# A change to a kernel

A Trainium2 kernel in Tile. Each change is traced through the code before it is run; then its result is given, and at the end why.

## The inputs

From the reference program:

~~~python
D_MODEL = 2048
BATCH = 1
SEQ = 512
DEPTH = 1
CHUNK = 64
D_MIX = D_MODEL
D_LRU = D_MIX // 2
D_POOL = D_MIX - D_LRU
LRU_HEADS = 16
LRU_HEAD_DIM = D_LRU // LRU_HEADS
CONV_WIDTH = 4
LRU_C = 8.0
POOL_WINDOWS = (2, 4, 8, 16)
POOL_GROUPS = len(POOL_WINDOWS)
POOL_GROUP_DIM = D_POOL // POOL_GROUPS
D_FF = ((8 * D_MODEL + 3 * 256 - 1) // (3 * 256)) * 256
N_MOD = 6
EPS = 1e-6
kernel_name = "hybrid_rglru_pool_swiglu_adaln"
_drawn_inputs = setup_inputs
def setup_inputs(seed: int = 0) -> dict:
    key = jax.random.key(seed)
    ks = jax.random.split(key, 24)
    f32 = jnp.float32
    nrm = lambda k, shape, s: jax.random.normal(k, shape, f32) * s
    a0 = jax.random.uniform(ks[12], (DEPTH, D_LRU), f32, 0.9, 0.999)
    s0 = a0 ** (1.0 / LRU_C)
    lam = jnp.log(s0) - jnp.log1p(-s0)
    return {
        "x": nrm(ks[0], (BATCH, SEQ, D_MODEL), 1.0),
        "c": nrm(ks[1], (BATCH, D_MODEL), 1.0),
        "w_ada": nrm(ks[2], (DEPTH, D_MODEL, N_MOD * D_MODEL), 0.5 * D_MODEL ** -0.5),
        "b_ada": nrm(ks[3], (DEPTH, N_MOD * D_MODEL), 0.02),
        "g_norm_mix": 1.0 + nrm(ks[4], (DEPTH, D_MODEL), 0.05),
        "w_in": nrm(ks[5], (DEPTH, D_MODEL, 2 * D_LRU + D_POOL), D_MODEL ** -0.5),
        "w_conv": nrm(ks[6], (DEPTH, CONV_WIDTH, D_LRU), CONV_WIDTH ** -0.5),
        "b_conv": nrm(ks[7], (DEPTH, D_LRU), 0.02),
        "w_rg_a": nrm(ks[8], (DEPTH, LRU_HEADS, LRU_HEAD_DIM, LRU_HEAD_DIM), LRU_HEAD_DIM ** -0.5),
        "b_rg_a": nrm(ks[9], (DEPTH, D_LRU), 0.02),
        "w_rg_i": nrm(ks[10], (DEPTH, LRU_HEADS, LRU_HEAD_DIM, LRU_HEAD_DIM), LRU_HEAD_DIM ** -0.5),
        "b_rg_i": nrm(ks[11], (DEPTH, D_LRU), 0.02),
        "lru_lambda": lam,
        "w_pool": nrm(ks[13], (DEPTH, POOL_GROUPS, POOL_GROUP_DIM, POOL_GROUP_DIM), POOL_GROUP_DIM ** -0.5),
        "ls_pool": 1.0 + nrm(ks[14], (DEPTH, POOL_GROUPS, POOL_GROUP_DIM), 0.1),
        "w_out": nrm(ks[15], (DEPTH, D_MIX, D_MODEL), D_MIX ** -0.5),
        "g_norm_ffn": 1.0 + nrm(ks[16], (DEPTH, D_MODEL), 0.05),
        "w_ffn_gate": nrm(ks[17], (DEPTH, D_MODEL, D_FF), D_MODEL ** -0.5),
        "w_ffn_up": nrm(ks[18], (DEPTH, D_MODEL, D_FF), D_MODEL ** -0.5),
        "w_ffn_down": nrm(ks[19], (DEPTH, D_FF, D_MODEL), D_FF ** -0.5),
        "g_norm_final": 1.0 + nrm(ks[20], (D_MODEL,), 0.05),
    }
def setup_inputs(seed=0):
    import zlib
    import numpy as np
    out = dict(_drawn_inputs(seed))
    spreads = {}
    factors = {'g_norm_mix': 3.609,
     'b_conv': 4.122,
     'b_rg_a': 25.373,
     'b_rg_i': 8.0,
     'ls_pool': 2.951,
     'g_norm_ffn': 3.991}
    for name, (base, spread) in spreads.items():
        noise = np.random.default_rng([zlib.crc32(name.encode()), seed]).standard_normal(out[name].shape)
        drawn = base * np.exp(spread * noise) if base else spread * noise
        out[name] = __import__('jax').numpy.asarray(drawn.astype(out[name].dtype))
    for name, factor in factors.items():
        out[name] = (out[name] * factor).astype(out[name].dtype)
    return out
~~~

## The kernel

This version passes the check below.

~~~python
from collections import deque
from contextlib import ExitStack
import concourse.bass as bass
import concourse.tile as tile
from concourse import mybir
from concourse._compat import with_exitstack
from concourse.masks import make_identity
F32 = mybir.dt.float32
F32R = mybir.dt.float32r
I32 = mybir.dt.int32
AF = mybir.ActivationFunctionType
ALU = mybir.AluOpType
P = 128
D = 2048
T = 512
NT = T // P
KD = D // P
DL = D // 2
NL = DL // P
HD = 64
DFF = 5632
KF = DFF // P
CW = 4
EPS = 1e-6
WINDOWS = (2, 4, 8, 16)
PADW = 16
GELU_C0 = 0.7978845608028654
GELU_C1 = GELU_C0 * 0.044715
ADA_CHUNKS = (1, 1, 2, 2, 2, 2, 2, 2, 2)
GROUP_ENDS = (1, 2, 4, 6, 10, 16)
LOOKAHEAD = 2
RATE_A = 0.5
HELD = 6
EARLY = 0.65
RATE_B = 2.0
RATE_C = 2.6
RATE_D = 1.5
FFN_BLOCKS = (6, 6, 6, 6, 6, 6, 6, 2)
@with_exitstack
def hybrid_trunk(ctx: ExitStack, tc: tile.TileContext, a: dict, out: bass.AP):
    nc = tc.nc
    ctx.enter_context(nc.allow_non_contiguous_dma(reason="parameter rows"))
    const = ctx.enter_context(tc.tile_pool(name="const", bufs=1))
    pool = ctx.enter_context(tc.tile_pool(name="pool", bufs=1))
    psum = ctx.enter_context(tc.tile_pool(name="psum", bufs=1, space=bass.MemoryType.PSUM))
    ctx.enter_context(tc.manual_schedule())
    ids = iter(range(1 << 20))
    def blk(dt=F32):
        return pool.tile([P, PADW + T], dt, tag="blk", bufs=70, name=f"b{next(ids)}")[:, 0:T]
    def padded():
        return pool.tile([P, PADW + T], F32, tag="blk", bufs=70, name=f"b{next(ids)}")
    def stage(tag, bufs, n0, n1, dt=F32):
        t = pool.tile([P, 1024], dt, tag=tag, bufs=bufs, name=f"{tag}{next(ids)}")
        return t[:, 0:n0 * n1].rearrange("p (a b) -> p a b", a=n0)
    def mmps():
        return psum.tile([P, 512], F32, tag="mm", bufs=8, name=f"mm{next(ids)}")
    def load(src, n0, n1):
        t = stage("raw", 6, n0, n1)
        nc.sync.dma_start(out=t, in_=src)
        return t
    def split_into(src, hi, lo):
        nc.scalar.activation(out=hi, in_=src, func=AF.Copy)
        nc.vector.tensor_tensor(out=lo, in0=src, in1=hi.bitcast(F32), op=ALU.subtract)
    def weights(src, n0, n1):
        raw = load(src, n0, n1)
        hi = stage("hi", 4, n0, n1, F32R)
        lo = stage("lo", 4, n0, n1, F32R)
        split_into(raw, hi, lo)
        return hi, lo
    def mm3(ps, l, r, start, stop):
        nc.tensor.matmul(ps, l[0], r[0], start=start, stop=False)
        nc.tensor.matmul(ps, l[0], r[1], start=False, stop=False)
        nc.tensor.matmul(ps, l[1], r[0], start=False, stop=stop)
    def split_new(src):
        hi, lo = blk(F32R), blk(F32R)
        split_into(src, hi, lo)
        return hi, lo
    ident = const.tile([P, P], F32, name="ident")
    make_identity(nc, ident)
    ones = const.tile([P, P], F32, name="ones")
    nc.vector.memset(ones, 1.0)
    ones_r = const.tile([P, P], F32R, name="ones_r")
    nc.vector.tensor_copy(out=ones_r, in_=ones)
    rows_c = const.tile([16, P], F32, name="rows_c")
    nc.scalar.dma_start(out=rows_c, in_=a["c"][0].rearrange("(r p) -> r p", p=P))
    rows_b = const.tile([72, P], F32, name="rows_b")
    nc.gpsimd.dma_start(out=rows_b[0:32, :], in_=a["w_conv"][0].rearrange("i (r p) -> (i r) p", p=P))
    nc.gpsimd.dma_start(out=rows_b[32:40, :], in_=a["b_conv"][0].rearrange("(r p) -> r p", p=P))
    nc.gpsimd.dma_start(out=rows_b[40:48, :], in_=a["b_rg_a"][0].rearrange("(r p) -> r p", p=P))
    nc.gpsimd.dma_start(out=rows_b[48:56, :], in_=a["b_rg_i"][0].rearrange("(r p) -> r p", p=P))
    nc.gpsimd.dma_start(out=rows_b[56:64, :], in_=a["lru_lambda"][0].rearrange("(r p) -> r p", p=P))
    nc.gpsimd.dma_start(out=rows_b[64:72, :], in_=a["ls_pool"][0].rearrange("g (r p) -> (g r) p", p=P))
    rows_a = const.tile([96, P], F32, name="rows_a")
    b_ada = a["b_ada"][0].rearrange("(r p) -> r p", p=P)
    nc.gpsimd.dma_start(out=rows_a[0:32, :], in_=b_ada[0:32, :])
    nc.gpsimd.dma_start(out=rows_a[32:64, :], in_=b_ada[48:80, :])
    nc.gpsimd.dma_start(out=rows_a[64:80, :], in_=a["g_norm_mix"][0].rearrange("(r p) -> r p", p=P))
    nc.gpsimd.dma_start(out=rows_a[80:96, :], in_=a["g_norm_ffn"][0].rearrange("(r p) -> r p", p=P))
    c_act = const.tile([P, KD], F32, name="c_act")
    tp = mmps()
    nc.tensor.transpose(out=tp[:, 0:16], in_=rows_c, identity=ident[0:16, 0:16])
    nc.scalar.activation(out=c_act, in_=tp[:, 0:16], func=AF.Silu)
    cols_a = const.tile([P, 96], F32, name="cols_a")
    cols_b = const.tile([P, 72], F32, name="cols_b")
    def param_columns(rows, cols, n):
        tp = mmps()
        nc.tensor.transpose(out=tp[:, 0:n], in_=rows, identity=ident[0:n, 0:n])
        nc.vector.tensor_copy(out=cols, in_=tp[:, 0:n])
    def rstd_from(ss, n):
        def col(tag):
            return const.tile([P, NT], F32, tag="rs_" + tag, bufs=4, name=f"rs{tag}{next(ids)}")[:, 0:n]
        v, s, r, q, r2 = (col(x) for x in "vsrqo")
        nc.vector.reduce_sum(out=v, in_=ss, axis=mybir.AxisListType.X)
        nc.vector.tensor_scalar(out=v, in0=v, scalar1=1.0 / D, scalar2=EPS, op0=ALU.mult, op1=ALU.add)
        nc.scalar.activation(out=s, in_=v, func=AF.Sqrt)
        nc.vector.reciprocal(out=r, in_=s)
        nc.vector.tensor_tensor(out=q, in0=r, in1=r, op=ALU.mult)
        nc.vector.tensor_tensor(out=q, in0=q, in1=v, op=ALU.mult)
        nc.vector.tensor_scalar(out=q, in0=q, scalar1=-0.5, scalar2=1.5, op0=ALU.mult, op1=ALU.add)
        nc.vector.tensor_tensor(out=r2, in0=q, in1=r, op=ALU.mult)
        return r2
    x2 = a["x"][0]
    xs = [[None] * 4 for _ in range(NT)]
    ss1 = const.tile([P, NT, 4], F32, name="ss1")
    for t in range(NT):
        for q in range(4):
            xt = blk()
            nc.sync.dma_start(out=xt, in_=x2[t * P:(t + 1) * P, q * 512:(q + 1) * 512])
            xs[t][q] = xt
            junk = blk()
            nc.scalar.activation(out=junk, in_=xt, func=AF.Square, accum_out=ss1[:, t, q:q + 1])
    rstd1 = rstd_from(ss1, NT)
    def scale_x(q):
        for t in range(NT):
            nc.vector.tensor_scalar(out=xs[t][q], in0=xs[t][q], scalar1=rstd1[:, t:t + 1], scalar2=None, op0=ALU.mult)
    w_ada = a["w_ada"][0].rearrange("(ko p) (s n) -> p ko s n", p=P, s=6)
    sh = [const.tile([P, KD], F32, name=f"sh{i}") for i in range(2)]
    gs = [const.tile([P, KD], F32, name=f"gs{i}") for i in range(2)]
    def ada_fma(acc, w, k):
        col = c_act[:, k:k + 1]
        acc = acc[k % 2]
        if k < 2:
            nc.vector.tensor_scalar(out=acc, in0=w, scalar1=col, scalar2=None, op0=ALU.mult)
        else:
            nc.vector.scalar_tensor_tensor(out=acc, in0=w, scalar=col, in1=acc, op0=ALU.mult, op1=ALU.add)
    def ada_columns(which, k0, nk, delay=0):
        ncols = nk * P
        acc = [blk()[:, 0:2 * ncols] for _ in range(2)]
        nko = 512 // ncols
        for ko in range(0, KD, nko):
            w = stage("raw", 6, nko, 2 * ncols)
            for i in range(2):
                nc.sync.dma_start(out=w[:, :, i * ncols:(i + 1) * ncols],
                                  in_=w_ada[:, ko:ko + nko, 3 * which + i, k0 * P:k0 * P + ncols])
            for i in range(nko):
                ada_fma(acc, w[:, i, :], ko + i)
            yield
        for _ in range(delay):
            yield
        ps = mmps()
        for j in range(2 * nk):
            for i in range(2):
                nc.tensor.matmul(ps[:, j:j + 1], acc[i][:, j * P:(j + 1) * P], ones[:, 0:1], start=i == 0, stop=i == 1)
        b0 = which * 32
        g = gs[which][:, k0:k0 + nk]
        nc.vector.tensor_tensor(out=g, in0=ps[:, nk:2 * nk], in1=cols_a[:, b0 + 16 + k0:b0 + 16 + k0 + nk], op=ALU.add)
        gn = cols_a[:, 64 + 16 * which + k0:64 + 16 * which + k0 + nk]
        nc.vector.scalar_tensor_tensor(out=g, in0=g, scalar=1.0, in1=gn, op0=ALU.add, op1=ALU.mult)
        nc.vector.tensor_tensor(out=sh[which][:, k0:k0 + nk], in0=ps[:, 0:nk], in1=cols_a[:, b0 + k0:b0 + k0 + nk], op=ALU.add)
    def ada_rows(which, q, dst, delay=0):
        acc, bias = [blk(), blk()], blk()
        col = (which * 3 + 2) * D + q * 512
        nc.sync.dma_start(out=bias, in_=a["b_ada"][:, col:col + 512].broadcast_to([P, 512]))
        for ko in range(0, KD, 2):
            w = load(w_ada[:, ko:ko + 2, 3 * which + 2, q * 512:(q + 1) * 512], 2, 512)
            for i in range(2):
                ada_fma(acc, w[:, i, :], ko + i)
            yield
        nc.gpsimd.tensor_tensor(out=acc[0], in0=acc[0], in1=acc[1], op=ALU.add)
        yield
        hi, lo = split_new(acc[0])
        for _ in range(delay):
            yield
        ps = mmps()
        nc.tensor.matmul(ps, ones_r, hi, start=True, stop=False)
        nc.tensor.matmul(ps, ones_r, lo, start=False, stop=True)
        dst[q] = blk()
        nc.vector.tensor_tensor(out=dst[q], in0=ps, in1=bias, op=ALU.add)
    side = deque()
    credit = [0.0]
    def tick(rate):
        credit[0] += rate
        while credit[0] >= 1.0:
            credit[0] -= 1.0
            while side:
                if next(side[0], side) is not side:
                    break
                side.popleft()
    def finish_side():
        while side:
            for _ in side.popleft():
                pass
        credit[0] = 0.0
    pend = deque()
    deferred = []
    steps_at = {}
    slot_no = [None]
    def at(slot, fn, *args):
        steps_at.setdefault(slot, []).append((fn, args))
    def after(n, fn):
        deferred.append([n, fn])
    def run_next():
        run, w = pend.popleft()
        run(*w)
        for d in list(deferred):
            d[0] -= 1
            if d[0] <= 0:
                deferred.remove(d)
                d[1]()
    def push(src, n0, n1, run, rate=0.0):
        if slot_no[0] is not None:
            for fn, args in steps_at.pop(slot_no[0], []):
                fn(*args)
            slot_no[0] += 1
        tick(rate)
        pend.append((run, weights(src, n0, n1)))
        if len(pend) > LOOKAHEAD:
            run_next()
    def drain():
        while pend:
            run_next()
    w_in = a["w_in"][0].rearrange("(ko p) n -> p ko n", p=P)
    h = [None] * KD
    def make_h(k):
        ps = mmps()
        for t in range(NT):
            nc.tensor.transpose(out=ps[:, t * P:(t + 1) * P], in_=xs[t][k // 4][:, (k % 4) * P:(k % 4 + 1) * P], identity=ident)
        hi, lo, full = blk(F32R), blk(F32R), blk()
        nc.scalar.activation(out=full, in_=ps, func=AF.Identity, scale=gs[0][:, k:k + 1], bias=sh[0][:, k:k + 1])
        split_into(full, hi, lo)
        h[k] = (hi, lo)
    proj = {}
    held = {n: mmps() for n in range(HELD)}
    def held_job(k0, nk, n0, m):
        def run(hi, lo):
            for k in range(nk):
                for j in range(m):
                    mm3(held[n0 + j], (hi[:, k, j * P:(j + 1) * P], lo[:, k, j * P:(j + 1) * P]), h[k0 + k],
                        k0 + k == 0, k0 + k == KD - 1)
            if k0 + nk == KD:
                for n in range(n0, n0 + m):
                    proj[n] = blk()
                    nc.scalar.activation(out=proj[n], in_=held.pop(n), func=AF.Copy)
        return w_in[:, k0:k0 + nk, n0 * P:(n0 + m) * P], nk, m * P, run
    def group_job(k0, nk, n0, m):
        def run(hi, lo):
            for j in range(m):
                n = n0 + j
                ps = mmps()
                for k in range(nk):
                    mm3(ps, (hi[:, k, j * P:(j + 1) * P], lo[:, k, j * P:(j + 1) * P]), h[k0 + k], k == 0, k == nk - 1)
                if k0 == 0:
                    if n < NL:
                        proj[n] = blk()
                    else:
                        pd = padded()
                        nc.gpsimd.memset(pd[:, 0:PADW], 0.0)
                        proj[n] = pd
                    nc.scalar.activation(out=proj[n][:, -T:], in_=ps, func=AF.Copy)
                else:
                    dst = proj[n][:, -T:]
                    nc.vector.tensor_tensor(out=dst, in0=ps, in1=dst, op=ALU.add)
        return w_in[:, k0:k0 + nk, n0 * P:(n0 + m) * P], nk, m * P, run
    def merge(x, y):
        z = sorted([((i + 0.5) / len(x), 0, i) for i in range(len(x))] + [((i + 0.5) / len(y), 1, i) for i in range(len(y))])
        return [(x, y)[w][i] for _, w, i in z]
    starts = [sum(ADA_CHUNKS[:i]) for i in range(len(ADA_CHUNKS))]
    first = ada_columns(0, 0, ADA_CHUNKS[0], 1)
    for _ in range(KD // 4 + 1):
        next(first)
    param_columns(rows_a, cols_a, 96)
    scale_x(0)
    for _ in first:
        pass
    make_h(0)
    param_columns(rows_b, cols_b, 72)
    def project(tiles, done):
        n0, m = tiles[0], len(tiles)
        pss = []
        def run_at(k0):
            def run(hi, lo):
                if k0 == 0:
                    pss.extend(mmps() for _ in tiles)
                for j, ps in enumerate(pss):
                    for k in range(4):
                        mm3(ps, (hi[:, k, j * P:(j + 1) * P], lo[:, k, j * P:(j + 1) * P]), h[k0 + k], k0 + k == 0, k0 + k == KD - 1)
                if k0 + 4 == KD:
                    done(pss)
            return run
        for k0 in range(0, KD, 4):
            push(w_in[:, k0:k0 + 4, n0 * P:(n0 + m) * P], 4, m * P, run_at(k0), RATE_B)
    yt = [None] * KD
    tiny = const.tile([P, 1], F32, name="tiny")
    nc.vector.memset(tiny, 1e-36)
    def lru_conv(j):
        xr = proj.pop(j)
        cv = blk()
        nc.scalar.activation(out=cv, in_=xr, func=AF.Identity, scale=cols_b[:, 24 + j:25 + j], bias=cols_b[:, 32 + j:33 + j])
        for s in (1, 2, 3):
            r = (3 - s) * 8 + j
            nc.vector.scalar_tensor_tensor(out=cv[:, s:], in0=xr[:, 0:T - s], scalar=cols_b[:, r:r + 1], in1=cv[:, s:],
                                           op0=ALU.mult, op1=ALU.add)
        return cv, split_new(cv)
    def lru_gates(j, cv, parts):
        gates = []
        for g in range(2):
            ps = mmps()
            wh, wl = bd[g][j // 4]
            mm3(ps, (wh[:, j % 4, :], wl[:, j % 4, :]), parts, True, True)
            gt = blk()
            nc.scalar.activation(out=gt, in_=ps, func=AF.Sigmoid, bias=cols_b[:, 40 + 8 * g + j:41 + 8 * g + j])
            gates.append(gt)
        nc.gpsimd.tensor_tensor(out=cv, in0=cv, in1=gates[1], op=ALU.mult)
        return gates[0], cv
    def lru_decay(j, r, cv):
        dec = blk()
        nc.scalar.activation(out=dec, in_=r, func=AF.Exp, scale=spn[:, j:j + 1])
        nc.scalar.activation(out=r, in_=r, func=AF.Tanh, scale=sp[:, j:j + 1])
        nc.vector.scalar_tensor_tensor(out=cv, in0=dec, scalar=1.0, in1=cv, op0=ALU.add, op1=ALU.mult)
        return dec, r, cv
    def lru_scan(j, dec, u, cv):
        nc.scalar.activation(out=u, in_=u, func=AF.Sqrt, bias=tiny)
        nc.vector.tensor_tensor(out=cv, in0=cv, in1=u, op=ALU.mult)
        nc.vector.tensor_tensor_scan(out=u, data0=dec, data1=cv, initial=0.0, op0=ALU.mult, op1=ALU.add)
        return u
    def gelu_in(j, ps):
        gr, t1 = blk(), blk()
        nc.scalar.activation(out=gr, in_=ps, func=AF.Copy, scale=0.5)
        nc.scalar.activation(out=t1, in_=ps, func=AF.Square)
        nc.gpsimd.tensor_scalar(out=t1, in0=t1, scalar1=2.0 * GELU_C1, scalar2=2.0 * GELU_C0, op0=ALU.mult, op1=ALU.add)
        nc.gpsimd.tensor_tensor(out=t1, in0=t1, in1=gr, op=ALU.mult)
        return gr, t1
    def lru_out(j, hr, gr, t1):
        nc.scalar.activation(out=t1, in_=t1, func=AF.Tanh)
        nc.gpsimd.tensor_tensor(out=gr, in0=gr, in1=hr, op=ALU.mult)
        nc.vector.scalar_tensor_tensor(out=gr, in0=t1, scalar=1.0, in1=gr, op0=ALU.add, op1=ALU.mult)
        yt[j] = split_new(gr)
    w_pool = a["w_pool"][0]
    inv = const.tile([P, PADW], F32, name="inv")
    for i in range(PADW):
        nc.gpsimd.memset(inv[:, i:i + 1], 1.0 / (i + 1))
    def pool_sums(g, j):
        w = WINDOWS[g]
        cur, sft = proj[16 + 2 * g + j], 1
        while sft < w:
            nxt = padded()
            lo = 2 * sft - 1
            nc.gpsimd.tensor_tensor(out=nxt[:, lo:], in0=cur[:, lo:], in1=cur[:, lo - sft:PADW + T - sft], op=ALU.add)
            cur, sft = nxt, 2 * sft
        return cur
    def pool_mean(g, j, cur):
        w = WINDOWS[g]
        xp = proj.pop(16 + 2 * g + j)
        o = blk()
        nc.vector.scalar_tensor_tensor(out=o, in0=cur[:, PADW:], scalar=1.0 / w, in1=xp[:, PADW:], op0=ALU.mult, op1=ALU.subtract)
        nc.vector.tensor_tensor(out=o[:, 0:w - 1], in0=cur[:, PADW:PADW + w - 1], in1=inv[:, 0:w - 1], op=ALU.mult)
        nc.vector.tensor_tensor(out=o[:, 0:w - 1], in0=o[:, 0:w - 1], in1=xp[:, PADW:PADW + w - 1], op=ALU.subtract)
        return split_new(o)
    def pool_map(g, pooled):
        wh, wl = weights(w_pool[g].rearrange("(ko p) n -> p ko n", p=P), 2, 256)
        for j in range(2):
            ps = mmps()
            for k in range(2):
                mm3(ps, (wh[:, k, j * P:(j + 1) * P], wl[:, k, j * P:(j + 1) * P]), pooled[k], k == 0, k == 1)
            col = cols_b[:, 64 + 2 * g + j:65 + 2 * g + j]
            hi, lo = blk(F32R), blk(F32R)
            nc.scalar.activation(out=hi, in_=ps, func=AF.Copy, scale=col)
            nc.vector.scalar_tensor_tensor(out=lo, in0=ps, scalar=col, in1=hi.bitcast(F32), op0=ALU.mult, op1=ALU.subtract)
            yt[NL + 2 * g + j] = (hi, lo)
    gt1 = [None] * 4
    for q in range(4):
        side.append(ada_rows(0, q, gt1, 2))
    for k0 in range(0, KD, 2):
        side.append(ada_columns(1, k0, 2, 2))
    def small(tag, dt=F32):
        return const.tile([P, NL], dt, tag="sm_" + tag, bufs=1, name=f"sm_{tag}{next(ids)}")
    sp = small("sp")
    lam = cols_b[:, 56:64]
    zc, kk, r, pl, e2 = small("z"), small("k"), small("r"), small("p"), small("e", I32)
    ts, stt, tt = nc.vector.tensor_scalar, nc.vector.scalar_tensor_tensor, nc.vector.tensor_tensor
    stt(out=zc, in0=lam, scalar=-1.0, in1=lam, op0=ALU.mult, op1=ALU.min)
    ts(out=zc, in0=zc, scalar1=-87.0, scalar2=None, op0=ALU.max)
    magic = 12582912.0
    ts(out=kk, in0=zc, scalar1=1.4426950408889634, scalar2=magic, op0=ALU.mult, op1=ALU.add)
    ts(out=kk, in0=kk, scalar1=-magic, scalar2=None, op0=ALU.add)
    stt(out=r, in0=kk, scalar=-0.693359375, in1=zc, op0=ALU.mult, op1=ALU.add)
    stt(out=r, in0=kk, scalar=2.12194440e-4, in1=r, op0=ALU.mult, op1=ALU.add)
    ts(out=pl, in0=r, scalar1=1.0 / 5040, scalar2=None, op0=ALU.mult)
    for cf in (1.0 / 720, 1.0 / 120, 1.0 / 24, 1.0 / 6, 0.5, 1.0):
        stt(out=pl, in0=pl, scalar=cf, in1=r, op0=ALU.add, op1=ALU.mult)
    ts(out=e2, in0=kk, scalar1=127.0, scalar2=8388608.0, op0=ALU.add, op1=ALU.mult)
    y = small("y")
    stt(out=y, in0=pl, scalar=1.0, in1=e2.bitcast(F32), op0=ALU.add, op1=ALU.mult)
    ts(out=r, in0=y, scalar1=2.0, scalar2=None, op0=ALU.add)
    nc.vector.reciprocal(out=r, in_=r)
    tt(out=y, in0=y, in1=r, op=ALU.mult)
    tt(out=r, in0=y, in1=y, op=ALU.mult)
    ts(out=pl, in0=r, scalar1=1.0 / 17, scalar2=None, op0=ALU.mult)
    for n in (15, 13, 11, 9, 7, 5, 3):
        stt(out=pl, in0=pl, scalar=1.0 / n, in1=r, op0=ALU.add, op1=ALU.mult)
    stt(out=pl, in0=pl, scalar=1.0, in1=y, op0=ALU.add, op1=ALU.mult)
    ts(out=zc, in0=lam, scalar1=-1.0, scalar2=0.0, op0=ALU.mult, op1=ALU.max)
    stt(out=sp, in0=pl, scalar=2.0, in1=zc, op0=ALU.mult, op1=ALU.add)
    spn = small("spn")
    ts(out=spn, in0=sp, scalar1=-8.0, scalar2=None, op0=ALU.mult)
    ts(out=sp, in0=sp, scalar1=4.0, scalar2=None, op0=ALU.mult)
    bd = []
    for name in ("w_rg_a", "w_rg_i"):
        raw = stage("raw", 6, NL, P)
        nc.gpsimd.memset(raw, 0.0)
        src = a[name][0].rearrange("(r two) i j -> two i r j", two=2)
        nc.sync.dma_start(out=raw[0:HD, :, 0:HD], in_=src[0])
        nc.sync.dma_start(out=raw[HD:P, :, HD:P], in_=src[1])
        halves = []
        for i in range(2):
            hi, lo = (blk(F32R).rearrange("p (a b) -> p a b", a=4) for _ in range(2))
            split_into(raw[:, 4 * i:4 * i + 4, :], hi, lo)
            halves.append((hi, lo))
        bd.append(halves)
    gstart = 0
    late = []
    for ci, (c0, nk) in enumerate(zip(starts, ADA_CHUNKS)):
        nx = starts[ci + 1] if ci + 1 < len(starts) else None
        if nx is not None:
            side.append(ada_columns(0, nx, ADA_CHUNKS[ci + 1]))
        jobs = []
        n0 = 0
        while n0 < HELD:
            m = min(8 // nk, HELD - n0)
            jobs.append(held_job(c0, nk, n0, m))
            n0 += m
        if c0 + nk in GROUP_ENDS:
            gk = c0 + nk - gstart
            gj = []
            for base, cnt in ((HELD, NL - HELD), (22, 2), (20, 2), (18, 2), (16, 2)):
                n0 = base
                while n0 < base + cnt:
                    m = min(max(1, 8 // gk), base + cnt - n0)
                    gj.append(group_job(gstart, gk, n0, m))
                    n0 += m
            if nx is None:
                late = gj
            else:
                jobs = merge(jobs, gj)
            gstart = c0 + nk
        steps = KD * (ADA_CHUNKS[ci + 1] if nx is not None else 0) / 4
        early = max(1, int(len(jobs) * EARLY))
        for ji, job in enumerate(jobs):
            if ji == early:
                finish_side()
                if nx is not None:
                    for k in range(nx, nx + ADA_CHUNKS[ci + 1]):
                        if k % 4 == 0:
                            scale_x(k // 4)
                        make_h(k)
            push(*job, rate=steps / early if ji < early else 0.0)
        if early >= len(jobs):
            finish_side()
            if nx is not None:
                for k in range(nx, nx + ADA_CHUNKS[ci + 1]):
                    if k % 4 == 0:
                        scale_x(k // 4)
                    make_h(k)
    conv, gate, dec, hr, gl, pm = {}, {}, {}, {}, {}, {}
    def do_conv(j):
        conv[j] = lru_conv(j)
    def do_gates(j):
        gate[j] = lru_gates(j, *conv.pop(j))
    def do_decay(j):
        dec[j] = lru_decay(j, *gate.pop(j))
    def do_scan(j):
        hr[j] = lru_scan(j, *dec.pop(j))
    def do_out(j):
        lru_out(j, hr.pop(j), *gl.pop(j))
    def do_sums(g):
        pm[g] = [pool_sums(g, j) for j in range(2)]
    def do_means(g):
        pm[g] = [pool_mean(g, j, pm[g][j]) for j in range(2)]
    def do_map(g):
        pool_map(g, pm.pop(g))
    def do_gelu(p):
        def done(pss):
            for i in range(2):
                gl[2 * p + i] = gelu_in(2 * p + i, pss[i])
        return done
    for j in range(4):
        at(2 + j, do_conv, j)
        at(4 + j, do_gates, j)
        at(8, do_decay, j)
        at(9 + j // 2, do_scan, j)
        at(10 + j, do_conv, j + 4)
        at(12 + j, do_gates, j + 4)
        at(17, do_decay, j + 4)
        at(18 + j // 2, do_scan, j + 4)
    for j in range(8):
        at((17, 22, 26, 30)[j // 2] + j % 2, do_out, j)
    for i, g in enumerate((3, 2, 1, 0)):
        s0 = (7, 10, 13, 20)[i]
        at(s0, do_sums, g)
        at(s0 + 3, do_means, g)
        at(s0 + 5, do_map, g)
    slot_no[0] = 0
    for job in late:
        push(*job, rate=RATE_A)
    for p in range(4):
        project((8 + 2 * p, 9 + 2 * p), do_gelu(p))
    w_out = a["w_out"][0].rearrange("(ko p) n -> p ko n", p=P)
    korder = [14, 15, 12, 13, 10, 11, 8, 9, 0, 1, 2, 3, 4, 5, 6, 7]
    x1 = [[None] * 4 for _ in range(NT)]
    x1t = [None] * KD
    ss2 = const.tile([P, NT, 4], F32, name="ss2")
    def out_step(q, i, pss, xr):
        def run(hi, lo):
            if i == 0:
                pss.extend(mmps() for _ in range(NT))
            for t in range(NT):
                for k in range(2):
                    yk = yt[korder[i] + k]
                    mm3(pss[t], (yk[0][:, t * P:(t + 1) * P], yk[1][:, t * P:(t + 1) * P]), (hi[:, k, :], lo[:, k, :]),
                        i + k == 0, i + k == KD - 1)
            if i + 2 == KD:
                out_finish(q, pss, xr)
        return run
    def out_finish(q, pss, xr):
        for t in range(NT):
            tmp, o = blk(), xr[t]
            nc.vector.tensor_tensor(out=tmp, in0=pss[t], in1=gt1[q], op=ALU.mult)
            eng = nc.vector if q == 3 else nc.gpsimd
            eng.tensor_tensor(out=o, in0=tmp, in1=o, op=ALU.add)
            x1[t][q] = o
            nc.scalar.activation(out=tmp, in_=o, func=AF.Square, accum_out=ss2[:, t, q:q + 1])
        if q < 3:
            after(2, lambda: x1_transpose(q))
        else:
            x1_transpose(q)
            ffn_input()
    def x1_transpose(q):
        for k in range(4 * q, 4 * q + 4):
            ps = mmps()
            for t in range(NT):
                nc.tensor.transpose(out=ps[:, t * P:(t + 1) * P], in_=x1[t][q][:, (k % 4) * P:(k % 4 + 1) * P], identity=ident)
            x1t[k] = blk()
            nc.scalar.activation(out=x1t[k], in_=ps, func=AF.Copy)
    rbc = []
    h2 = [None] * KD
    def ffn_input():
        rb_ps = mmps()
        rstd2 = rstd_from(ss2, NT)
        for t in range(NT):
            dg = const.tile([P, P], F32, tag="diag", bufs=4, name=f"dg{t}")
            nc.vector.tensor_scalar(out=dg, in0=ident, scalar1=rstd2[:, t:t + 1], scalar2=None, op0=ALU.mult)
            nc.tensor.matmul(rb_ps[:, t * P:(t + 1) * P], ones, dg, start=True, stop=True)
        rbc.append(blk())
        nc.scalar.activation(out=rbc[0], in_=rb_ps, func=AF.Copy)
    def make_h2(k):
        hi, lo = blk(F32R), blk(F32R)
        full = x1t[k]
        nc.vector.scalar_tensor_tensor(out=full, in0=full, scalar=gs[1][:, k:k + 1], in1=rbc[0], op0=ALU.mult, op1=ALU.mult)
        nc.scalar.activation(out=hi, in_=full, func=AF.Identity, bias=sh[1][:, k:k + 1])
        nc.vector.scalar_tensor_tensor(out=lo, in0=full, scalar=sh[1][:, k:k + 1], in1=hi.bitcast(F32), op0=ALU.add, op1=ALU.subtract)
        h2[k] = (hi, lo)
    for q in range(4):
        xr = []
        for t in range(NT):
            xt = blk()
            nc.sync.dma_start(out=xt, in_=x2[t * P:(t + 1) * P, q * 512:(q + 1) * 512])
            xr.append(xt)
        pss = []
        for i in range(0, KD, 2):
            kp = korder[i]
            push(w_out[:, kp:kp + 2, q * 512:(q + 1) * 512], 2, 512, out_step(q, i, pss, xr), RATE_C)
    finish_side()
    wg = a["w_ffn_gate"][0].rearrange("(ko p) n -> p ko n", p=P)
    wu = a["w_ffn_up"][0].rearrange("(ko p) n -> p ko n", p=P)
    wd = a["w_ffn_down"][0].rearrange("(ko p) n -> p ko n", p=P)
    gt2 = [None] * 4
    for q in range(4):
        side.append(ada_rows(1, q, gt2, 2))
    gfin = [None] * 4
    def gate_up(n0, f):
        pss = [[], []]
        def run_at(k0, s):
            def run(hi, lo):
                if k0 == 0:
                    pss[s].extend(mmps() for _ in range(2))
                for k in range(k0, k0 + 4):
                    if h2[k] is None:
                        make_h2(k)
                for j in range(2):
                    for k in range(4):
                        mm3(pss[s][j], (hi[:, k, j * P:(j + 1) * P], lo[:, k, j * P:(j + 1) * P]), h2[k0 + k],
                            k0 + k == 0, k0 + k == KD - 1)
                if k0 + 4 == KD and s == 1:
                    for j in range(2):
                        sg = blk()
                        nc.scalar.activation(out=sg, in_=pss[0][j], func=AF.Silu)
                        nc.vector.tensor_tensor(out=sg, in0=sg, in1=pss[1][j], op=ALU.mult)
                        f.append(split_new(sg))
            return run
        for k0 in range(0, KD, 4):
            for s, wsrc in enumerate((wg, wu)):
                push(wsrc[:, k0:k0 + 4, n0 * P:(n0 + 2) * P], 4, 2 * P, run_at(k0, s), RATE_D)
    def evac(ps, t, q, gate):
        tmp = blk()
        nc.vector.tensor_tensor(out=tmp, in0=ps, in1=gate, op=ALU.mult)
        nc.gpsimd.tensor_tensor(out=x1[t][q], in0=x1[t][q], in1=tmp, op=ALU.add)
    def down(f0, nb, f, q):
        pss = []
        def run_at(i):
            def run(hi, lo):
                if i == 0:
                    pss.extend(mmps() for _ in range(NT))
                for t in range(NT):
                    for k in range(2):
                        fk = f[i + k]
                        mm3(pss[t], (fk[0][:, t * P:(t + 1) * P], fk[1][:, t * P:(t + 1) * P]), (hi[:, k, :], lo[:, k, :]),
                            i + k == 0, i + k == nb - 1)
                if i + 2 == nb:
                    for t in range(NT):
                        evac(pss[t], t, q, gt2[q])
            return run
        for i in range(0, nb, 2):
            push(wd[:, f0 + i:f0 + i + 2, q * 512:(q + 1) * 512], 2, 512, run_at(i))
    f0 = 0
    for bi, nb in enumerate(FFN_BLOCKS):
        f = []
        for n in range(0, nb, 2):
            gate_up(f0 + n, f)
        if bi == 0:
            finish_side()
        if bi < len(FFN_BLOCKS) - 1:
            for q in range(4):
                down(f0, nb, f, q)
        else:
            for q in range(4):
                gfin[q] = blk()
                nc.sync.dma_start(out=gfin[q], in_=a["g_norm_final"][None, q * 512:(q + 1) * 512].broadcast_to([P, 512]))
            ws = []
            for q in range(4):
                ws.append(weights(wd[:, f0:f0 + 2, q * 512:(q + 1) * 512], 2, 512))
                if pend:
                    run_next()
            drain()
            for t in range(NT):
                ss = const.tile([P, 1, 4], F32, tag="ss", bufs=4, name=f"ss3_{t}")
                for q in range(4):
                    ps = mmps()
                    for k in range(2):
                        fk = f[k]
                        mm3(ps, (fk[0][:, t * P:(t + 1) * P], fk[1][:, t * P:(t + 1) * P]), (ws[q][0][:, k, :], ws[q][1][:, k, :]),
                            k == 0, k == 1)
                    tmp = blk()
                    nc.vector.tensor_tensor(out=tmp, in0=ps, in1=gt2[q], op=ALU.mult)
                    nc.vector.tensor_tensor(out=x1[t][q], in0=x1[t][q], in1=tmp, op=ALU.add)
                    nc.scalar.activation(out=tmp, in_=x1[t][q], func=AF.Square, accum_out=ss[:, 0, q:q + 1])
                r = rstd_from(ss, 1)
                for q in range(4):
                    o = x1[t][q]
                    nc.vector.scalar_tensor_tensor(out=o, in0=o, scalar=r, in1=gfin[q], op0=ALU.mult, op1=ALU.mult)
                    nc.sync.dma_start(out=out[t * P:(t + 1) * P, q * 512:(q + 1) * 512], in_=o)
        f0 += nb
_INS = ["x", "c", "w_ada", "b_ada", "g_norm_mix", "w_in", "w_conv", "b_conv", "w_rg_a", "b_rg_a", "w_rg_i", "b_rg_i",
        "lru_lambda", "w_pool", "ls_pool", "w_out", "g_norm_ffn", "w_ffn_gate", "w_ffn_up", "w_ffn_down", "g_norm_final"]
def kernel(**inputs):
    import numpy as _np
    import concourse.bacc as _bacc
    from concourse.bass_utils import run_bass_kernel_spmd as _run
    nc = _bacc.Bacc("TRN2", target_bir_lowering=False, num_devices=1)
    arrays, args = {}, {}
    for name in _INS:
        v = _np.ascontiguousarray(inputs[name])
        arrays[f"in_{name}"] = v
        args[name] = nc.dram_tensor(f"in_{name}", v.shape, mybir.dt.from_np(v.dtype), kind="ExternalInput").ap()
    o = nc.dram_tensor("out_0", (T, D), F32, kind="ExternalOutput").ap()
    with tile.TileContext(nc) as tc:
        hybrid_trunk(tc, args, o)
    r = _run(nc, [arrays], core_ids=[0])
    return r.results[0]["out_0"].reshape(1, T, D)
~~~

## The check

Each version is built for the chip and then run in the instruction-level simulator with its race detector on. The run must end, and the outputs must be finite and agree with the reference within bounds. A version can fail by a data race, a semaphore race, a deadlock, NaN or inf, wrong values, a read of memory that it has not written, or a refusal by the build. The simulator fills memory that was never written with NaN and refuses most reads of bytes that still belong to an earlier tile. Tile gives a tile its slot at its first write; tiles of one tag take their slots in the order in which the code first writes them, while other ready work may be reordered; a deadlock over slots is found when the kernel is built. The race detector takes semaphore waits and drains, with what follows from them, as order. Queue order serves between TensorE's matmuls and transposes, except in the row-tile case below; on another engine it does not order a compute instruction's write after an earlier compute instruction's read, whatever the distance. It also counts as data races, when nothing orders them, two engines on one PSUM bank and 32-partition quadrant, reads included; two matmuls from different row tiles of one tiling mode into one bank and quadrant; and two Pool instructions in which different Q7 cores both read or both write the same 16 partitions, the cores being counted from each operand's start partition. A wait on an engine's compute instruction covers its earlier compute instructions. Most reads of SBUF or PSUM bytes last written under another tensor's name are refused, padding included.

## Change 1, to the kernel above

~~~diff
--- before.py
+++ after.py
@@ -29,9 +29,11 @@
 ADA_CHUNKS = (1, 1, 2, 2, 2, 2, 2, 2, 2)
 GROUP_ENDS = (1, 2, 4, 6, 10, 16)
 LOOKAHEAD = 2
+RAW = 6
+BLK = 73
+SPLIT = 3
 RATE_A = 0.5
 HELD = 6
-EARLY = 0.65
 RATE_B = 2.0
 RATE_C = 2.6
 RATE_D = 1.5
@@ -46,16 +48,16 @@
     ctx.enter_context(tc.manual_schedule())
     ids = iter(range(1 << 20))
     def blk(dt=F32):
-        return pool.tile([P, PADW + T], dt, tag="blk", bufs=70, name=f"b{next(ids)}")[:, 0:T]
+        return pool.tile([P, PADW + T], dt, tag="blk", bufs=BLK, name=f"b{next(ids)}")[:, 0:T]
     def padded():
-        return pool.tile([P, PADW + T], F32, tag="blk", bufs=70, name=f"b{next(ids)}")
+        return pool.tile([P, PADW + T], F32, tag="blk", bufs=BLK, name=f"b{next(ids)}")
     def stage(tag, bufs, n0, n1, dt=F32):
         t = pool.tile([P, 1024], dt, tag=tag, bufs=bufs, name=f"{tag}{next(ids)}")
         return t[:, 0:n0 * n1].rearrange("p (a b) -> p a b", a=n0)
     def mmps():
         return psum.tile([P, 512], F32, tag="mm", bufs=8, name=f"mm{next(ids)}")
     def load(src, n0, n1):
-        t = stage("raw", 6, n0, n1)
+        t = stage("raw", RAW, n0, n1)
         nc.sync.dma_start(out=t, in_=src)
         return t
     def split_into(src, hi, lo):
@@ -63,8 +65,8 @@
         nc.vector.tensor_tensor(out=lo, in0=src, in1=hi.bitcast(F32), op=ALU.subtract)
     def weights(src, n0, n1):
         raw = load(src, n0, n1)
-        hi = stage("hi", 4, n0, n1, F32R)
-        lo = stage("lo", 4, n0, n1, F32R)
+        hi = stage("hi", SPLIT, n0, n1, F32R)
+        lo = stage("lo", SPLIT, n0, n1, F32R)
         split_into(raw, hi, lo)
         return hi, lo
     def mm3(ps, l, r, start, stop):
@@ -143,31 +145,36 @@
             nc.vector.tensor_scalar(out=acc, in0=w, scalar1=col, scalar2=None, op0=ALU.mult)
         else:
             nc.vector.scalar_tensor_tensor(out=acc, in0=w, scalar=col, in1=acc, op0=ALU.mult, op1=ALU.add)
-    def ada_columns(which, k0, nk, delay=0):
+    def ada_columns(which, k0, nk, then=None):
         ncols = nk * P
         acc = [blk()[:, 0:2 * ncols] for _ in range(2)]
         nko = 512 // ncols
         for ko in range(0, KD, nko):
-            w = stage("raw", 6, nko, 2 * ncols)
+            w = stage("raw", RAW, nko, 2 * ncols)
             for i in range(2):
                 nc.sync.dma_start(out=w[:, :, i * ncols:(i + 1) * ncols],
                                   in_=w_ada[:, ko:ko + nko, 3 * which + i, k0 * P:k0 * P + ncols])
             for i in range(nko):
                 ada_fma(acc, w[:, i, :], ko + i)
             yield
-        for _ in range(delay):
-            yield
-        ps = mmps()
-        for j in range(2 * nk):
-            for i in range(2):
-                nc.tensor.matmul(ps[:, j:j + 1], acc[i][:, j * P:(j + 1) * P], ones[:, 0:1], start=i == 0, stop=i == 1)
-        b0 = which * 32
-        g = gs[which][:, k0:k0 + nk]
-        nc.vector.tensor_tensor(out=g, in0=ps[:, nk:2 * nk], in1=cols_a[:, b0 + 16 + k0:b0 + 16 + k0 + nk], op=ALU.add)
-        gn = cols_a[:, 64 + 16 * which + k0:64 + 16 * which + k0 + nk]
-        nc.vector.scalar_tensor_tensor(out=g, in0=g, scalar=1.0, in1=gn, op0=ALU.add, op1=ALU.mult)
-        nc.vector.tensor_tensor(out=sh[which][:, k0:k0 + nk], in0=ps[:, 0:nk], in1=cols_a[:, b0 + k0:b0 + k0 + nk], op=ALU.add)
-    def ada_rows(which, q, dst, delay=0):
+        ps = []
+        def reduce():
+            ps.append(mmps())
+            for j in range(2 * nk):
+                for i in range(2):
+                    nc.tensor.matmul(ps[0][:, j:j + 1], acc[i][:, j * P:(j + 1) * P], ones[:, 0:1], start=i == 0, stop=i == 1)
+        def finish():
+            b0 = which * 32
+            g = gs[which][:, k0:k0 + nk]
+            nc.vector.tensor_tensor(out=g, in0=ps[0][:, nk:2 * nk], in1=cols_a[:, b0 + 16 + k0:b0 + 16 + k0 + nk], op=ALU.add)
+            nc.vector.tensor_tensor(out=sh[which][:, k0:k0 + nk], in0=ps[0][:, 0:nk], in1=cols_a[:, b0 + k0:b0 + k0 + nk], op=ALU.add)
+            gn = cols_a[:, 64 + 16 * which + k0:64 + 16 * which + k0 + nk]
+            nc.vector.scalar_tensor_tensor(out=g, in0=g, scalar=1.0, in1=gn, op0=ALU.add, op1=ALU.mult)
+            if then:
+                then()
+        later(1, reduce)
+        later(3, finish)
+    def ada_rows(which, q, dst):
         acc, bias = [blk(), blk()], blk()
         col = (which * 3 + 2) * D + q * 512
         nc.sync.dma_start(out=bias, in_=a["b_ada"][:, col:col + 512].broadcast_to([P, 512]))
@@ -176,30 +183,42 @@
             for i in range(2):
                 ada_fma(acc, w[:, i, :], ko + i)
             yield
+        parts, ps = [], []
+        def reduce():
+            ps.append(mmps())
+            nc.tensor.matmul(ps[0], ones_r, parts[0][0], start=True, stop=False)
+            nc.tensor.matmul(ps[0], ones_r, parts[0][1], start=False, stop=True)
+        def finish():
+            dst[q] = blk()
+            nc.vector.tensor_tensor(out=dst[q], in0=ps[0], in1=bias, op=ALU.add)
         nc.gpsimd.tensor_tensor(out=acc[0], in0=acc[0], in1=acc[1], op=ALU.add)
-        yield
-        hi, lo = split_new(acc[0])
-        for _ in range(delay):
-            yield
-        ps = mmps()
-        nc.tensor.matmul(ps, ones_r, hi, start=True, stop=False)
-        nc.tensor.matmul(ps, ones_r, lo, start=False, stop=True)
-        dst[q] = blk()
-        nc.vector.tensor_tensor(out=dst[q], in0=ps, in1=bias, op=ALU.add)
+        later(2, lambda: parts.append(split_new(acc[0])))
+        later(4, reduce)
+        later(6, finish)
     side = deque()
     credit = [0.0]
+    coming = []
+    def later(n, fn):
+        coming.append([n, fn])
+    def unit():
+        while side:
+            if next(side[0], side) is not side:
+                break
+            side.popleft()
+        due = [c for c in coming if c[0] <= 1]
+        for c in coming:
+            c[0] -= 1
+        coming[:] = [c for c in coming if c[0] > 0]
+        for c in due:
+            c[1]()
     def tick(rate):
         credit[0] += rate
         while credit[0] >= 1.0:
             credit[0] -= 1.0
-            while side:
-                if next(side[0], side) is not side:
-                    break
-                side.popleft()
+            unit()
     def finish_side():
-        while side:
-            for _ in side.popleft():
-                pass
+        while side or coming:
+            unit()
         credit[0] = 0.0
     pend = deque()
     deferred = []
@@ -237,12 +256,26 @@
             nc.tensor.transpose(out=ps[:, t * P:(t + 1) * P], in_=xs[t][k // 4][:, (k % 4) * P:(k % 4 + 1) * P], identity=ident)
         hi, lo, full = blk(F32R), blk(F32R), blk()
         nc.scalar.activation(out=full, in_=ps, func=AF.Identity, scale=gs[0][:, k:k + 1], bias=sh[0][:, k:k + 1])
-        split_into(full, hi, lo)
-        h[k] = (hi, lo)
+        nc.scalar.activation(out=hi, in_=full, func=AF.Copy)
+        def rest():
+            nc.vector.tensor_tensor(out=lo, in0=full, in1=hi.bitcast(F32), op=ALU.subtract)
+            h[k] = (hi, lo)
+        later(2, rest)
+    def make_hs(k0, nk):
+        def go():
+            for k in range(k0, k0 + nk):
+                if k % 4 == 0:
+                    scale_x(k // 4)
+                make_h(k)
+        return go
+    def need_h(k):
+        while h[k] is None:
+            unit()
     proj = {}
     held = {n: mmps() for n in range(HELD)}
     def held_job(k0, nk, n0, m):
         def run(hi, lo):
+            need_h(k0 + nk - 1)
             for k in range(nk):
                 for j in range(m):
                     mm3(held[n0 + j], (hi[:, k, j * P:(j + 1) * P], lo[:, k, j * P:(j + 1) * P]), h[k0 + k],
@@ -267,23 +300,21 @@
                         nc.gpsimd.memset(pd[:, 0:PADW], 0.0)
                         proj[n] = pd
                     nc.scalar.activation(out=proj[n][:, -T:], in_=ps, func=AF.Copy)
+                elif k0 + nk < KD:
+                    dst, tmp = proj[n][:, -T:], blk()
+                    nc.scalar.activation(out=tmp, in_=ps, func=AF.Copy)
+                    nc.gpsimd.tensor_tensor(out=dst, in0=tmp, in1=dst, op=ALU.add)
                 else:
                     dst = proj[n][:, -T:]
                     nc.vector.tensor_tensor(out=dst, in0=ps, in1=dst, op=ALU.add)
         return w_in[:, k0:k0 + nk, n0 * P:(n0 + m) * P], nk, m * P, run
-    def merge(x, y):
-        z = sorted([((i + 0.5) / len(x), 0, i) for i in range(len(x))] + [((i + 0.5) / len(y), 1, i) for i in range(len(y))])
-        return [(x, y)[w][i] for _, w, i in z]
     starts = [sum(ADA_CHUNKS[:i]) for i in range(len(ADA_CHUNKS))]
-    first = ada_columns(0, 0, ADA_CHUNKS[0], 1)
-    for _ in range(KD // 4 + 1):
-        next(first)
+    param_columns(rows_b, cols_b, 72)
+    for c0, nk in zip(starts, ADA_CHUNKS):
+        side.append(ada_columns(0, c0, nk, make_hs(c0, nk)))
+    for _ in range(KD * ADA_CHUNKS[0] // 4):
+        unit()
     param_columns(rows_a, cols_a, 96)
-    scale_x(0)
-    for _ in first:
-        pass
-    make_h(0)
-    param_columns(rows_b, cols_b, 72)
     def project(tiles, done):
         n0, m = tiles[0], len(tiles)
         pss = []
@@ -377,11 +408,6 @@
             nc.scalar.activation(out=hi, in_=ps, func=AF.Copy, scale=col)
             nc.vector.scalar_tensor_tensor(out=lo, in0=ps, scalar=col, in1=hi.bitcast(F32), op0=ALU.mult, op1=ALU.subtract)
             yt[NL + 2 * g + j] = (hi, lo)
-    gt1 = [None] * 4
-    for q in range(4):
-        side.append(ada_rows(0, q, gt1, 2))
-    for k0 in range(0, KD, 2):
-        side.append(ada_columns(1, k0, 2, 2))
     def small(tag, dt=F32):
         return const.tile([P, NL], dt, tag="sm_" + tag, bufs=1, name=f"sm_{tag}{next(ids)}")
     sp = small("sp")
@@ -416,7 +442,7 @@
     ts(out=sp, in0=sp, scalar1=4.0, scalar2=None, op0=ALU.mult)
     bd = []
     for name in ("w_rg_a", "w_rg_i"):
-        raw = stage("raw", 6, NL, P)
+        raw = stage("raw", RAW, NL, P)
         nc.gpsimd.memset(raw, 0.0)
         src = a[name][0].rearrange("(r two) i j -> two i r j", two=2)
         nc.sync.dma_start(out=raw[0:HD, :, 0:HD], in_=src[0])
@@ -428,49 +454,29 @@
             halves.append((hi, lo))
         bd.append(halves)
     gstart = 0
-    late = []
-    for ci, (c0, nk) in enumerate(zip(starts, ADA_CHUNKS)):
-        nx = starts[ci + 1] if ci + 1 < len(starts) else None
-        if nx is not None:
-            side.append(ada_columns(0, nx, ADA_CHUNKS[ci + 1]))
-        jobs = []
+    jobs = []
+    for c0, nk in zip(starts, ADA_CHUNKS):
+        end = c0 + nk
+        new = []
         n0 = 0
         while n0 < HELD:
             m = min(8 // nk, HELD - n0)
-            jobs.append(held_job(c0, nk, n0, m))
+            new.append(held_job(c0, nk, n0, m))
             n0 += m
-        if c0 + nk in GROUP_ENDS:
-            gk = c0 + nk - gstart
-            gj = []
-            for base, cnt in ((HELD, NL - HELD), (22, 2), (20, 2), (18, 2), (16, 2)):
+        if end in GROUP_ENDS:
+            gk = end - gstart
+            for base, cnt in ((HELD, NL - HELD), (22, 2), (20, 2), (18, 2), (16, 2)) if end == KD else ((HELD, NL - HELD), (2 * NL, NL)):
                 n0 = base
                 while n0 < base + cnt:
                     m = min(max(1, 8 // gk), base + cnt - n0)
-                    gj.append(group_job(gstart, gk, n0, m))
+                    new.append(group_job(gstart, gk, n0, m))
                     n0 += m
-            if nx is None:
-                late = gj
-            else:
-                jobs = merge(jobs, gj)
-            gstart = c0 + nk
-        steps = KD * (ADA_CHUNKS[ci + 1] if nx is not None else 0) / 4
-        early = max(1, int(len(jobs) * EARLY))
-        for ji, job in enumerate(jobs):
-            if ji == early:
-                finish_side()
-                if nx is not None:
-                    for k in range(nx, nx + ADA_CHUNKS[ci + 1]):
-                        if k % 4 == 0:
-                            scale_x(k // 4)
-                        make_h(k)
-            push(*job, rate=steps / early if ji < early else 0.0)
-        if early >= len(jobs):
-            finish_side()
-            if nx is not None:
-                for k in range(nx, nx + ADA_CHUNKS[ci + 1]):
-                    if k % 4 == 0:
-                        scale_x(k // 4)
-                    make_h(k)
+            gstart = end
+        jobs.append(new)
+    late = jobs.pop()
+    for ci, new in enumerate(jobs):
+        for job in new:
+            push(*job, rate=KD * ADA_CHUNKS[ci + 1] / 4 / len(new))
     conv, gate, dec, hr, gl, pm = {}, {}, {}, {}, {}, {}
     def do_conv(j):
         conv[j] = lru_conv(j)
@@ -494,28 +500,35 @@
                 gl[2 * p + i] = gelu_in(2 * p + i, pss[i])
         return done
     for j in range(4):
-        at(2 + j, do_conv, j)
-        at(4 + j, do_gates, j)
-        at(8, do_decay, j)
+        at(1 + j, do_conv, j)
+        at(3 + j, do_gates, j)
+        at(7, do_decay, j)
         at(9 + j // 2, do_scan, j)
         at(10 + j, do_conv, j + 4)
         at(12 + j, do_gates, j + 4)
-        at(17, do_decay, j + 4)
-        at(18 + j // 2, do_scan, j + 4)
+        at(17 + 3 * (j // 2), do_decay, j + 4)
+        at(19 + 3 * (j // 2), do_scan, j + 4)
     for j in range(8):
-        at((17, 22, 26, 30)[j // 2] + j % 2, do_out, j)
+        at((16, 22, 26, 30)[j // 2] + j % 2, do_out, j)
     for i, g in enumerate((3, 2, 1, 0)):
-        s0 = (7, 10, 13, 20)[i]
+        s0 = (7, 10, 14, 22)[i]
         at(s0, do_sums, g)
-        at(s0 + 3, do_means, g)
-        at(s0 + 5, do_map, g)
+        at(s0 + 4, do_means, g)
+        at(s0 + 6, do_map, g)
+    gt1 = [None] * 4
+    for q in range(4):
+        side.append(ada_rows(0, q, gt1))
+    for k0 in range(0, KD, 2):
+        side.append(ada_columns(1, k0, 2))
+    for job in late[:2]:
+        push(*job)
     slot_no[0] = 0
-    for job in late:
+    for job in late[2:]:
         push(*job, rate=RATE_A)
     for p in range(4):
         project((8 + 2 * p, 9 + 2 * p), do_gelu(p))
     w_out = a["w_out"][0].rearrange("(ko p) n -> p ko n", p=P)
-    korder = [14, 15, 12, 13, 10, 11, 8, 9, 0, 1, 2, 3, 4, 5, 6, 7]
+    korder = [0, 1, 2, 3, 14, 15, 12, 13, 10, 11, 8, 9, 4, 5, 6, 7]
     x1 = [[None] * 4 for _ in range(NT)]
     x1t = [None] * KD
     ss2 = const.tile([P, NT, 4], F32, name="ss2")
@@ -585,7 +598,7 @@
     wd = a["w_ffn_down"][0].rearrange("(ko p) n -> p ko n", p=P)
     gt2 = [None] * 4
     for q in range(4):
-        side.append(ada_rows(1, q, gt2, 2))
+        side.append(ada_rows(1, q, gt2))
     gfin = [None] * 4
     def gate_up(n0, f):
         pss = [[], []]
@@ -647,7 +660,13 @@
                 nc.sync.dma_start(out=gfin[q], in_=a["g_norm_final"][None, q * 512:(q + 1) * 512].broadcast_to([P, 512]))
             ws = []
             for q in range(4):
-                ws.append(weights(wd[:, f0:f0 + 2, q * 512:(q + 1) * 512], 2, 512))
+                src = wd[:, f0:f0 + 2, q * 512:(q + 1) * 512]
+                if q < 3:
+                    whi, wlo = weights(src, 2, 512)
+                    ws.append([(whi[:, k, :], wlo[:, k, :]) for k in range(2)])
+                else:
+                    raw = load(src, 2, 512)
+                    ws.append([split_new(raw[:, k, :]) for k in range(2)])
                 if pend:
                     run_next()
             drain()
@@ -657,7 +676,7 @@
                     ps = mmps()
                     for k in range(2):
                         fk = f[k]
-                        mm3(ps, (fk[0][:, t * P:(t + 1) * P], fk[1][:, t * P:(t + 1) * P]), (ws[q][0][:, k, :], ws[q][1][:, k, :]),
+                        mm3(ps, (fk[0][:, t * P:(t + 1) * P], fk[1][:, t * P:(t + 1) * P]), ws[q][k],
                             k == 0, k == 1)
                     tmp = blk()
                     nc.vector.tensor_tensor(out=tmp, in0=ps, in1=gt2[q], op=ALU.mult)
~~~

### Trace

1. Hunks in order.
- Constants: `blk` 70→73 slots, `hi`/`lo` 4→3, `RAW` stays 6.
- `ada_columns` and `ada_rows`: their tails become `later` callbacks; a PSUM bank now spans units.
- `unit`, `later` and `finish_side` drive `side` and `coming`.
- `make_h`: `lo` comes two units later. `need_h` is added to `held_job`.
- `group_job`: middle groups evacuate by ScalarE into a `blk`, then a Pool add.
- Start-up: `param_columns(rows_b…)` first, four units, then `rows_a`.
- Job lists: no merge, last chunk is `late`. The `at` table and `korder` move.
- Tail: the q=3 down weights go into `blk` tiles.

2. Space. A `blk` slot is 528·4 = 2112 bytes, so 3 more add 6336. `hi` and `lo` lose one 4096-byte slot each, −8192. The net is −1856 bytes per partition, so space shrinks.

3. Is `cols_a` read before it is written? Chunk 0 has nko=4 and yields at units 1 to 4. `rows_a` is transposed after unit 4. Unit 5 exhausts the generator; `later(1, reduce)` is due in that same unit, `finish` in unit 7, `rest` in unit 9. `finish` comes after the `cols_a` write and writes `gs`, `sh` before `then()` calls `make_h`. That closes it.

4. Can `h[k]` be None at a matmul, or `need_h` spin? Each held job calls `need_h(k0 + nk - 1)`. All `rest` callbacks of a chunk fall in one unit, in k order. Group jobs follow the held jobs of their own chunk. All nine generators are in `side` from the start, so `unit` always makes progress until h[15]. No callback calls `unit`, so there is no re-entry; `later` inside a callback appends after `coming[:]` is rebuilt, so nothing is lost.

5. Slots. `late` is 2 held + 10 group jobs (gk=6, m=1). With two pending, item i runs in the push of slot i+2, and late[0] in slot 0, late[1] in slot 1.
- `do_conv(0)` at slot 1 needs proj[0], set in slot 0. Conv 4, 6 and 7 at 10, 12 and 13 are later than slots 1, 2 and 3.
- Gates 3 at 6, decay at 7, scans at 9 and 10. Gates 7 at 15, decay 20, scan 22, out 30 and 31.
- `do_out(0)` at 16 needs item 13, run in slot 15. Item 17 runs in 19 (out 22), item 21 in 23 (out 26), item 25 in 27 (out 30).
- Pool g=3 needs item 3 (slot 5), sums at 7; g=0 needs item 9 (slot 11), sums at 22, map at 28.
All producers precede consumers.

6. `korder`. w_out item 26 runs in slot 28 with yt[0,1] (made 16, 17); item 27 uses yt[2,3] (22, 23); item 31 runs in 33 with yt[8,9] (28); item 32 in 34 with yt[4,5] (26, 27); item 33 in 35 with yt[6,7] (30, 31). The weight rows use the same `kp`. Consistent.

7. Do three `hi` slots deadlock? Steady state: two pending plus the one just split is 3, then the oldest runs. In `pool_map`, two pending plus the pool weights is 3; its matmuls are written before the next `weights`, so its slot is free. Tail: 2 pending + W0 = 3, run one, W1, run one, W2 = 3. q=3 takes only `raw` and four `blk`s. `ws[q][k]` is an (hi, lo) pair in both branches, as `mm3` indexes it.

8. Do 73 `blk` slots suffice? Units before `late` total about 66 (two extra from `need_h`), 69 after slot 0; the `ada_rows` generators end near units 75, 83, 91, 99.
- Slot 7: h 32, bd 8, proj 12, decay 12, sums 3 with the transient, side 3 = 70. The first bd halves die after gates 3, so it is really 66.
- Slot 14's push, unit 84: h 32, bd 4, proj 4, conv 3, gates 6, hr 4, yt 4, pools 6, side 8 = 71.
- Slot 18, unit 92: main 62 + side 9 = 71.
- Slot 20: h 32, proj 2, decay 6, hr 4, yt 12, pool 4, gelu 4, side 6, transient 2 = 72.
- The `xr` loads before slot 26: main 64 + side 6 + 4 would be 74. But items 22 and 23 have already read h[0..7] for the last time, freeing 16, so 58.
A float shortfall in `credit` (4/3 three times gives 1.9999…) does not move the count in slot 0: `need_h` brings it to 69 there either way. Tight, but it fits.

9. FFN: x1 16, h2 32, f 8, side about 9, or f 12 with gt2 4: at most the high sixties. It fits.

10. PSUM. Held 6, one `ps` between `reduce` and `finish`, one transient: 8. `finish` reads `ps[0]` before `make_h` takes a bank. Reductions are at least 4 units apart and last 2. w_out holds 4 plus 1 plus transients. It closes.

11. Legality. The new Pool add reads `tmp` and `dst`, both SBUF, all from partition 0; PSUM is read by ScalarE only, as the Trainium skill's PSUM page on GpSimd demands. `dst` was written by the first group under its own name. Orders across engines come from Tile's tracking. The q=3 splits read `raw[:, k, :]` as [128, 512], all loaded.

12. Do the gates exist in time? gt1[0..3] finish by about unit 104, in slot 24, before `out_finish`. gs[1] is complete by `finish_side`, which now also empties `coming`, ahead of `gate_up`; gt2 likewise ahead of `down`.

13. Weighing: arithmetic is unchanged apart from summation order. The riskiest item is the `blk` peak of 72 in slot 20, closed by `reduce` having released its hi/lo at the third unit after the generator's end. A pass is the forecast; slot deadlock is the remaining doubt.

Verdict before the run: it passes the check (chance of passing: 80 in 100).

### Result

The version passed the check.

## Why change 1 passed

A near version deadlocked:

~~~text
DeadlockException: Deadlock detected!
Tile b672_2967 (needed by I-2969, InstActivation from kernel.py::370) is waiting for a slot of tag 'blk' of pool 'pool' (bufs=73); all of that tag's slots are held by b115_475, b117_482, b141_590, b142_591, b145_600, b146_601, b199_826, b200_827, b203_836, b204_837, b253_1068, b254_1069, b257_1078, b258_1079, b294_1240, b295_1241, b298_1250, b299_1251, b346_1526, b347_1527, b350_1536, b351_1537, b379_1682, b380_1683, b383_1692, b384_1693, b412_1851, b413_1852, b416_1861, b417_1862, b465_2082, b474_2125, b507_2284, b527_2354, b544_2420, b547_2429, b552_2446, b559_2484, b562_2493, b569_2515, b57 [cut]
[cut]
~~~

From that version to this one:

~~~diff
--- before.py
+++ after.py
@@ -507,6 +507,6 @@
         at(10 + j, do_conv, j + 4)
         at(12 + j, do_gates, j + 4)
-        at(18, do_decay, j + 4)
-        at(20 + j // 2, do_scan, j + 4)
+        at(17 + 3 * (j // 2), do_decay, j + 4)
+        at(19 + 3 * (j // 2), do_scan, j + 4)
     for j in range(8):
         at((16, 22, 26, 30)[j // 2] + j % 2, do_out, j)
@@ -661,5 +661,11 @@
             ws = []
             for q in range(4):
-                ws.append(weights(wd[:, f0:f0 + 2, q * 512:(q + 1) * 512], 2, 512))
+                src = wd[:, f0:f0 + 2, q * 512:(q + 1) * 512]
+                if q < 3:
+                    whi, wlo = weights(src, 2, 512)
+                    ws.append([(whi[:, k, :], wlo[:, k, :]) for k in range(2)])
+                else:
+                    raw = load(src, 2, 512)
+                    ws.append([split_new(raw[:, k, :]) for k in range(2)])
                 if pend:
                     run_next()
@@ -671,5 +677,5 @@
                     for k in range(2):
                         fk = f[k]
-                        mm3(ps, (fk[0][:, t * P:(t + 1) * P], fk[1][:, t * P:(t + 1) * P]), (ws[q][0][:, k, :], ws[q][1][:, k, :]),
+                        mm3(ps, (fk[0][:, t * P:(t + 1) * P], fk[1][:, t * P:(t + 1) * P]), ws[q][k],
                             k == 0, k == 1)
                     tmp = blk()
~~~

The weakest place is the count of live `blk` tiles, 73 slots, while the last four recurrence heads pass from decay to scan. `do_decay` adds a `dec` tile per head, and `dec`, `r` and `cv` stay live until `do_scan` reduces them to one.

The near version put all four at `at(18, do_decay, j + 4)`, with scans at 20 and 21. After item 17 ran in slot 19 it held h 32, proj 2, decay 12, hr 2, yt 12, pool 4 and gelu 4. That makes 68, and side work of about 6 takes it to 74.

Its message fits. An `InstActivation` waits for a `blk` slot with all 73 held, and the printed holders include 28 tiles in consecutive pairs, as `make_h` creates them. The message names line 370; counted back from the hunk headers of the diffs, that is the `AF.Square` activation in `gelu_in`, the first write of `t1`. The list of holders is cut.

This version decays two heads at 17 and scans them at 19, before that slot's `run_next` reaches `gelu_in`. The other two decay at 20. The same items are then 64 in slot 20, and 72 with side 6 and transient 2. The other two hunks change only the tail, where four `weights` calls would need four `hi` slots of three; that is a separate fault, not the one that the message reports. The rule, that a new tile needs a free slot of its tag, comes from the message and the check's text. Such a deadlock yields no program.

On a chip. No chip run of this version is shown, and a pass in the simulator leaves that open.

The trace in hindsight. The forecast was right. Step 8 decided it: its slot 20 sum, 32+2+6+4+12+4+4+6+2 = 72, recounts correctly against 73, and the xr case recounts as 74 − 16 = 58. It left out that the split decay times keep the sum there. Step 9 gave only a rough total, and the `w_out` phase was not counted: at the start of q=3, yt 32, x1 with xr 16, x1t 8 and gt1 2 give 58 before side work and temporaries. The pass settles the doubt over slots in both phases.

To carry over. When a change moves allocation or release times under a nearly full tag, count that tag's live tiles at each shifted slot, in the order the code writes them, including side work and temporaries.
